# A change to a kernel

A Trainium2 kernel in Tile for eight cores. Each change is traced through the code before it is run; then its result is given, and at the end why.

## The inputs

From the reference program:

~~~python
D_MODEL = 1024
BATCH = 1
SEQ = 2048
DEPTH = 1
HG_HEADS = 4
HG_KDIM = 128
HG_VDIM = 128
HG_WIDTH = HG_HEADS * HG_KDIM
CHUNK = 32
LRU_WIDTH = 512
LRU_BLOCKS = 8
LRU_BLOCK_DIM = LRU_WIDTH // LRU_BLOCKS
CONV_WIDTH = 4
LRU_C = 8.0
D_MIX = HG_WIDTH + LRU_WIDTH
D_IN = 4 * HG_WIDTH + 2 * LRU_WIDTH
D_FF = -(-8 * D_MODEL // (3 * 256)) * 256
EPS = 1e-6
kernel_name = 'hybrid_hgrn2_rglru_parallel_heads'
_drawn_inputs = setup_float32
def setup_float32(seed: int = 0) -> dict:
    key = jax.random.key(0)
    ks = jax.random.split(key, 20)
    f32 = jnp.float32
    nrm = lambda k, shape, scale: (jax.random.normal(k, shape, f32) * scale)
    s_lru = jax.random.uniform(ks[12], (DEPTH, LRU_WIDTH), f32, 0.9, 0.999) ** (1.0 / LRU_C)
    return {
        'x': nrm(ks[0], (BATCH, SEQ, D_MODEL), 1.0),
        'mix_norm_w': 1.0 + nrm(ks[1], (DEPTH, D_MODEL), 0.02),
        'w_in': nrm(ks[2], (DEPTH, D_MODEL, D_IN), D_MODEL ** -0.5),
        'hg_lb': nrm(ks[3], (DEPTH + 1, HG_WIDTH), 0.5),
        'hg_norm_w': 1.0 + nrm(ks[4], (DEPTH, HG_VDIM), 0.02),
        'conv_w': nrm(ks[5], (DEPTH, CONV_WIDTH, LRU_WIDTH), CONV_WIDTH ** -0.5),
        'conv_b': nrm(ks[6], (DEPTH, LRU_WIDTH), 0.02),
        'lru_wa': nrm(ks[7], (DEPTH, LRU_BLOCKS, LRU_BLOCK_DIM, LRU_BLOCK_DIM), LRU_BLOCK_DIM ** -0.5),
        'lru_ba': nrm(ks[8], (DEPTH, LRU_WIDTH), 0.02),
        'lru_wx': nrm(ks[9], (DEPTH, LRU_BLOCKS, LRU_BLOCK_DIM, LRU_BLOCK_DIM), LRU_BLOCK_DIM ** -0.5),
        'lru_bx': nrm(ks[10], (DEPTH, LRU_WIDTH), 0.02),
        'lru_a': jnp.log(s_lru) - jnp.log1p(-s_lru),
        'w_out': nrm(ks[11], (DEPTH, D_MIX, D_MODEL), D_MIX ** -0.5),
        'ffn_norm_w': 1.0 + nrm(ks[13], (DEPTH, D_MODEL), 0.02),
        'w_gate_up': nrm(ks[14], (DEPTH, D_MODEL, 2 * D_FF), D_MODEL ** -0.5),
        'w_down': nrm(ks[15], (DEPTH, D_FF, D_MODEL), D_FF ** -0.5),
        'final_norm_w': 1.0 + nrm(ks[16], (D_MODEL,), 0.02),
    }
def setup_float32(seed=0):
    import zlib
    import numpy as np
    out = dict(_drawn_inputs(seed))
    spreads = {}
    factors = {'mix_norm_w': 3.557,
     'hg_norm_w': 6.789,
     'lru_ba': 29.469,
     'lru_bx': 26.912,
     'ffn_norm_w': 11.897,
     'final_norm_w': 8.159,
     'conv_b': 3.298}
    for name, (base, spread) in spreads.items():
        noise = np.random.default_rng([zlib.crc32(name.encode()), seed]).standard_normal(out[name].shape)
        drawn = base * np.exp(spread * noise) if base else spread * noise
        out[name] = __import__('jax').numpy.asarray(drawn.astype(out[name].dtype))
    for name, factor in factors.items():
        out[name] = (out[name] * factor).astype(out[name].dtype)
    return out
def setup_inputs():
    return {k: jnp.asarray(v).astype(jnp.bfloat16) for k, v in setup_float32(0).items()}
~~~

## The kernel

This version passes the check below.

~~~python
from contextlib import ExitStack
import concourse.bass as bass
from concourse import mybir
from concourse.masks import make_identity
from concourse.replica_groups import get_cc_xor_peer_info
F32 = mybir.dt.float32
BF = mybir.dt.bfloat16
U16 = mybir.dt.uint16
ACT = mybir.ActivationFunctionType
OP = mybir.AluOpType
AX = mybir.AxisListType
GROUP = [list(range(8))]
T = 256
D = 1024
KT = 8
NF = 22
EPS = 1e-6
LNEXP = "natural_log_exp_and_others"
def input_shard_spec():
    return {}
def kernel(tc, ins, outs):
    nc = tc.nc
    out = outs[0]
    x = ins["x"]
    PE, DVE, SC, PL, SP = nc.tensor, nc.vector, nc.scalar, nc.gpsimd, nc.sync
    with (
        tc.tile_pool(name="const", bufs=1) as cst,
        tc.tile_pool(name="wbig", bufs=1) as wbig,
        tc.tile_pool(name="wk", bufs=2) as wk,
        tc.tile_pool(name="ps", bufs=8, space=bass.MemoryType.PSUM) as psp,
        tc.manual_schedule(engines={mybir.EngineType.Activation, mybir.EngineType.PE, mybir.EngineType.DVE, mybir.EngineType.Pool}),
        ExitStack() as mid_stack,
        ExitStack() as mid_cc,
    ):
        ap_ = mid_stack.enter_context(tc.tile_pool(name="mid", bufs=1))
        def ps(shape, dt=F32):
            return psp.tile(shape, dt, tag="ps", name="ps")
        w_in = ins["w_in"][0].rearrange("(k p) n -> p k n", p=128)
        wslot = [wbig.tile([128, KT, 2, 512], BF, name="win%d" % i, tag="big%d" % i) for i in range(3)]
        wl, wf, wi, wq, wgg, wg_ = [wslot[i // 2][:, :, i % 2, :] for i in range(6)]
        SP.dma_start(out=wl[:, 0:4, 0:256], in_=w_in[:, 0:4, 2048:2304])
        pid = SP.partition_id()
        wz = cst.tile([128, 512], BF, name="wz")
        DVE.memset(wz[:], 0.0)
        xt = cst.tile([128, 2, D], BF, name="xt")
        xh = ap_.tile([3, D], BF, name="xh", tag="qt")
        for t in range(2):
            SP.dma_start(out=xt[:, t, :], in_=x[0, bass.ds(pid * T + t * 128, 128), :])
        SP.dma_start(out=xh[:], in_=x[0, bass.ds((pid * T + (2048 - 3)) % 2048, 3), :])
        prm = [cst.tile([36, 128], BF, name="prma"), cst.tile([21, 128], BF, name="prmb")]
        v128 = lambda a: a[:, :].rearrange("l (h p) -> (l h) p", p=128)
        SC.dma_start(out=prm[0][0:8, :], in_=v128(ins["mix_norm_w"]))
        SC.dma_start(out=prm[0][8:16, :], in_=v128(ins["hg_lb"]))
        SC.dma_start(out=prm[0][16:20, :], in_=v128(ins["lru_a"]))
        SC.dma_start(out=prm[0][20:36, :], in_=ins["conv_w"][0].rearrange("t (c p) -> (t c) p", p=128))
        ident = cst.tile([128, 128], BF, name="ident")
        make_identity(nc, ident[:])
        PL.dma_start(out=prm[1][8:12, :], in_=v128(ins["conv_b"]))
        PL.dma_start(out=prm[1][12:16, :], in_=v128(ins["lru_ba"]))
        PL.dma_start(out=prm[1][16:20, :], in_=v128(ins["lru_bx"]))
        PL.dma_start(out=prm[1][20:21, :], in_=ins["hg_norm_w"][:, :])
        PL.dma_start(out=prm[1][0:8, :], in_=v128(ins["ffn_norm_w"]))
        bd = cst.tile([128, 2, 4, 128], BF, name="bd")
        DVE.memset(bd[:], 0.0)
        def load_w(dst, c0):
            for hf in range(2):
                SP.dma_start(out=dst[:, :, hf * 256 : hf * 256 + 256], in_=w_in[:, :, c0 + hf * 256 : c0 + hf * 256 + 256])
        SP.dma_start(out=wl[:, 4:8, 0:256], in_=w_in[:, 4:8, 2048:2304])
        SP.dma_start(out=wl[:, :, 256:512], in_=w_in[:, :, 2304:2560])
        load_w(wf, 512)
        for i, n in enumerate(("lru_wa", "lru_wx")):
            for hf in range(2):
                SP.dma_start(
                    out=bd[64 * hf : 64 * hf + 64, i, :, 64 * hf : 64 * hf + 64],
                    in_=ins[n][0].rearrange("(c two) d e -> two d c e", two=2)[hf],
                )
        load_w(wi, 1024)
        load_w(wq, 0)
        load_w(wgg, 1536)
        load_w(wg_, 2560)
        wo = wbig.tile([128, KT, D], BF, name="wo", tag="big4")
        def load_wo(q):
            c = slice(q * 256, q * 256 + 256)
            return SP.dma_start(out=wo[:, :, c], in_=ins["w_out"][0].rearrange("(k p) n -> p k n", p=128)[:, :, c])
        load_wo(0)
        load_wo(1)
        w_gu = ins["w_gate_up"][0].rearrange("(k p) (two n) -> p k two n", p=128, two=2)
        gu = []
        def load_gu(tl, c):
            n = 512 if c < 5 else 256
            dmas = []
            for u in range(2):
                for hf in range(2):
                    ks = slice(4 * hf, 4 * hf + 4)
                    dmas.append(SP.dma_start(out=tl[:, ks, u, :], in_=w_gu[:, ks, u, c * 512 : c * 512 + n]))
            gu.append(tl)
            return dmas
        def load_gu_big(c):
            return load_gu(wbig.tile([128, KT, 2, 512], BF, name="gu%d" % c, tag="big%d" % (3, 0, 1, 2)[c]), c)
        zer = wz[:, 0:T]
        eps = cst.tile([128, 1], F32, name="eps")
        DVE.memset(eps[:], EPS)
        zcol = cst.tile([128, 1], F32, name="zcol")
        DVE.memset(zcol[:], 0.0)
        tiny = cst.tile([128, 1], F32, name="tiny")
        DVE.memset(tiny[:], 1e-18)
        ones = cst.tile([128, 128], BF, name="ones")
        DVE.memset(ones[:], 1.0 / 128)
        cmask = cst.tile([128, 128], BF, name="cmask")
        PL.memset(cmask[:], 1.0)
        PL.affine_select(out=cmask[:], in_=cmask[:], compare_op=OP.is_ge, fill=0.0, base=0,
                         pattern=[[1, 128]], channel_multiplier=-1)
        cst1 = cst.tile([128, 16, 32], F32, name="cst1")
        DVE.memset(cst1[:], 0.0)
        DVE.memset(cst1[:, :, 0:1], 1.0)
        strip = cst.tile([128, 16], F32, name="strip")
        DVE.memset(strip[:, 0:8], 1.0)
        DVE.memset(strip[:, 8:16], 0.0)
        pidv = DVE.partition_id()
        mj = cst.tile([128, 8], F32, name="mj")
        DVE.tensor_copy(mj[:], strip[:, bass.ds(8 - pidv, 8)])
        nmj = cst.tile([128, 8], F32, name="nmj")
        DVE.tensor_scalar(nmj[:], mj[:], -1.0, 1.0, op0=OP.mult, op1=OP.add)
        KC = ap_.tile([128, 4, 8, 128], BF, name="KC")
        for c in range(3):
            PL.memset(KC[:, c, :, 32 * (c + 1) : 128], 0.0)
        F = ap_.tile([128, 3, 12, 8], F32, name="F")
        PL.memset(F[:], 1.0)
        G = ap_.tile([128, 7, 8], F32, name="G")
        if True:
            SC.preload_act_table_set(LNEXP)
            ss = ap_.tile([128, 4], F32, name="ss")
            rs = cst.tile([128, 2], F32, name="rs")
            PC = cst.tile([128, 57], F32, name="PC")
            def params(i, o, n):
                pcp = ps([128, 64], BF)
                PE.transpose(pcp[:, 0:n], prm[i][:], ident[0:n, 0:n])
                return lambda: DVE.tensor_copy(PC[:, o : o + n], pcp[:, 0:n])
            def warm(n, p=None):
                p = ps([128, 512]) if p is None else p
                for _ in range(n):
                    PE.matmul(p[:], lhsT=zer[:, 0:128], rhs=wz[:], start=True, stop=True)
                return p
            def scaled_T(dst, src, diag, t, w, o, between=None):
                pa, pb, pc = ps([128, 4, 128]), ps([128, 3, 128]), ps([128, 1, 128])
                for k in range(KT):
                    p = pa[:, k, :] if k < 4 else pb[:, k - 4, :] if k < 7 else pc[:, 0, :]
                    PE.matmul(p, lhsT=src[:, k * 128 : k * 128 + 128], rhs=diag[:], start=True, stop=True)
                c = slice(o + 128 * t, o + 128 * t + 128)
                for k0, n, p in ((0, 2, pa[:, 0:2, :]), (2, 2, pa[:, 2:4, :]), (7, 1, pc[:])):
                    if k0 == 2 and between:
                        between()
                    DVE.tensor_tensor(dst[:, k0 : k0 + n, c], p, PC[:, w + k0 : w + k0 + n].unsqueeze(2).to_broadcast([128, n, 128]), op=OP.mult)
                for k in range(4, 7):
                    SC.activation(dst[:, k, c], pb[:, k - 4, :], ACT.Identity, scale=PC[:, w + k : w + k + 1])
            def row_norm(r, s_, b):
                SC.activation(r, s_, ACT.Ln, bias=b, scale=1.0 / D)
                SC.activation(r, r, ACT.Exp, scale=-0.5)
            xnT = ap_.tile([128, KT, 260], BF, name="xnT")
            wp = warm(7)
            mixw = PC[:, 0:8].unsqueeze(2)
            diags = [cst.tile([128, 128], BF, name="diag%d" % t) for t in range(2)]
            tp = ps([128, KT, 4], BF)
            pcopy = params(0, 0, 36)
            warm(1, wp)
            for k in range(KT):
                PE.transpose(tp[:, k, 0:3], xh[:, k * 128 : k * 128 + 128], ident[0:3, 0:3])
            warm(3, wp)
            def diag(t):
                DVE.tensor_scalar(diags[t][:], ident[:], rs[:, t : t + 1], None, op0=OP.mult)
            for t in range(2):
                junk = wk.tile([128, D], BF, name="junk")
                DVE.scalar_tensor_tensor(junk[:, 0:512], xt[:, t, 0:512], 1.0, xt[:, t, 0:512], op0=OP.mult, op1=OP.mult, accum_out=ss[:, 2 * t : 2 * t + 1])
                DVE.tensor_scalar(ss[:, 2 * t : 2 * t + 1], ss[:, 2 * t : 2 * t + 1], 1.0 / D, EPS, op0=OP.mult, op1=OP.add)
                SC.activation(junk[:, 512:D], xt[:, t, 512:D], ACT.Square, accum_out=ss[:, 2 * t + 1 : 2 * t + 2])
                row_norm(rs[:, t : t + 1], ss[:, 2 * t + 1 : 2 * t + 2], ss[:, 2 * t : 2 * t + 1])
            diag(0)
            pcopy()
            xhT = ap_.tile([128, KT, 3], BF, name="xhT")
            DVE.tensor_copy(xhT[:], tp[:, :, 0:3])
            xhq = ap_.tile([128, KT, 3], BF, name="xhq")
            DVE.tensor_tensor(xhq[:], xhT[:], xhT[:], op=OP.mult)
            scaled_T(xnT, xt[:, 0, :], diags[0], 0, 0, 4, lambda: diag(1))
            DVE.tensor_tensor(xhT[:], xhT[:], mixw.to_broadcast([128, 8, 3]), op=OP.mult)
            hp = ps([128, 4])
            hr = ap_.tile([128, 1, 3], F32, name="hr")
            for k in range(KT):
                PE.matmul(hp[:, 0:3], lhsT=ones[:], rhs=xhq[:, k, :], start=k == 0, stop=k == KT - 1)
            SC.activation(hr[:, 0, :], hp[:, 0:3], ACT.Ln, bias=eps[:], scale=0.125)
            SC.activation(hr[:], hr[:], ACT.Exp, scale=-0.5)
            def halo():
                DVE.tensor_scalar(hr[:], hr[:], mj[:, 0:1], None, op0=OP.mult)
                DVE.tensor_tensor(xnT[:, :, 1:4], xhT[:], hr[:].to_broadcast([128, 8, 3]), op=OP.mult)
            scaled_T(xnT, xt[:, 1, :], diags[1], 1, 0, 4, halo)
            xm = lambda k: xnT[:, k, 4:260]
            cdiag = cst.tile([128, 16, 128], BF, name="cdiag")
            for c in range(4):
                for tap in range(4):
                    i = tap * 4 + c
                    PL.tensor_scalar(cdiag[:, i, :], ident[:], PC[:, 20 + i : 21 + i], zcol[:], op0=OP.mult, op1=OP.add)
            lw = cst.tile([128, 24], F32, name="lw")
            h0, h1 = PC[:, 8:12], PC[:, 12:16]
            sp = cst.tile([128, 20], F32, name="sp")
            DVE.tensor_tensor(lw[:, 8:12], h0, h1, op=OP.max)
            DVE.tensor_scalar(sp[:, 0:4], PC[:, 16:20], -1.0, None, op0=OP.mult)
            DVE.tensor_tensor(lw[:, 0:4], h0, lw[:, 8:12], op=OP.subtract)
            DVE.tensor_tensor(lw[:, 4:8], h1, lw[:, 8:12], op=OP.subtract)
            DVE.tensor_tensor(sp[:, 4:8], sp[:, 0:4], PC[:, 16:20], op=OP.max)
            SC.activation(lw[:, 0:8], lw[:, 0:8], ACT.Exp)
            SC.activation(sp[:, 8:12], sp[:, 4:8], ACT.Exp, scale=-1.0)
            SC.activation(sp[:, 8:12], sp[:, 8:12], ACT.Ln, bias=1.0)
            SC.preload_act_table_set("sigmoid_and_others")
            DVE.tensor_tensor(lw[:, 8:12], lw[:, 0:4], lw[:, 4:8], op=OP.add)
            DVE.reciprocal(lw[:, 12:16], lw[:, 8:12])
            lb = cst.tile([128, 8], F32, name="lb")
            DVE.tensor_tensor(lb[:, 0:4], lw[:, 4:8], lw[:, 12:16], op=OP.mult)
            DVE.tensor_scalar(lb[:, 4:8], lb[:, 0:4], -1.0, None, op0=OP.mult)
            DVE.tensor_scalar(sp[:, 4:8], sp[:, 0:4], 0.0, None, op0=OP.max)
            DVE.tensor_tensor(sp[:, 12:16], sp[:, 4:8], sp[:, 8:12], op=OP.add)
            c8 = cst.tile([128, 12], F32, name="c8")
            for i, v in enumerate((8.0, -8.0, -16.0)):
                DVE.tensor_scalar(c8[:, 4 * i : 4 * i + 4], sp[:, 12:16], v, None, op0=OP.mult)
            def proj_fm(w, e0, p, n=2, at=0):
                for e in range(n):
                    for k in range(KT):
                        PE.matmul(p[:, at + e, :], lhsT=w[:, k, (e0 + e) * 128 : (e0 + e + 1) * 128], rhs=xm(k),
                                  start=k == 0, stop=k == KT - 1)
            vt = ap_.tile([128, 2, 512], BF, name="vt")
            def proj_v(t):
                p = ps([128, 512])
                for k in range(KT):
                    PE.matmul(p[:], lhsT=xnT[:, k, 4 + 128 * t : 132 + 128 * t], rhs=wi[:, k, :], start=k == 0, stop=k == KT - 1)
                return p
            lx = ap_.tile([128, 4, 260], BF, name="lx", tag="sq0")
            plx = [ps([128, 260]) for _ in range(4)]
            def proj_lx(c, c0, c1):
                for k in range(KT):
                    PE.matmul(plx[c][:, c0 - 1 : c1 - 1], lhsT=wl[:, k, c * 128 : c * 128 + 128], rhs=xnT[:, k, c0:c1], start=k == 0, stop=k == KT - 1)
            for c0, c1 in ((4, 132), (132, 260), (1, 4)):
                for c in range(2):
                    proj_lx(c, c0, c1)
            for c in range(4):
                if c > 1:
                    proj_lx(c, 1, 260)
                if c < 3:
                    SC.activation(lx[:, c, 1:260], plx[c][:, 0:259], ACT.Identity)
                else:
                    DVE.tensor_copy(lx[:, c, 1:260], plx[c][:, 0:259])
            params(1, 36, 21)()
            xc = ap_.tile([128, 4, T], BF, name="xc", tag="sq1")
            pf = ps([128, 2, T])
            proj_fm(wf, 0, pf, 1, 0)
            for c in range(4):
                p = ps([128, T])
                for tap in range(4):
                    PE.matmul(p[:], lhsT=cdiag[:, tap * 4 + c, :], rhs=lx[:, c, 1 + tap : 1 + tap + T], start=tap == 0, stop=tap == 3)
                if c % 2 == 0:
                    SC.activation(xc[:, c, :], p[:], ACT.Identity, bias=PC[:, 44 + c : 45 + c])
                else:
                    DVE.tensor_scalar(xc[:, c, :], p[:], PC[:, 44 + c : 45 + c], None, op0=OP.add)
            proj_fm(wf, 1, pf, 1, 1)
            sig = ap_.tile([128, 4, T], F32, name="sig", tag="t1")
            SC.activation(sig[:, 0:2, :], pf[:], ACT.Sigmoid, scale=-1.0)
            gps = {}
            for i in range(2):
                for g in range(2):
                    p = gps[i, g] = ps([128, 2, T])
                    for e in range(2):
                        PE.matmul(p[:, e, :], lhsT=bd[:, i, 2 * g + e, :], rhs=xc[:, 2 * g + e, :], start=True, stop=True)
            pf = ps([128, 2, T])
            proj_fm(wf, 2, pf)
            rg = ap_.tile([128, 4, T], F32, name="rg", tag="rg")
            ig = ap_.tile([128, 4, T], BF, name="ig")
            th = ap_.tile([128, 4, T], BF, name="th", tag="t0")
            rsum = ap_.tile([128, 4], F32, name="rsum")
            for c in range(4):
                SC.activation(rg[:, c, :], gps[0, c // 2][:, c % 2, :], ACT.Sigmoid, bias=PC[:, 48 + c : 49 + c], accum_out=rsum[:, c : c + 1])
            for c in range(2):
                SC.activation(th[:, c, :], rg[:, c, :], ACT.Tanh, scale=c8[:, c : c + 1])
            SC.activation(sig[:, 2:4, :], pf[:], ACT.Sigmoid, scale=-1.0)
            for c in range(2, 4):
                SC.activation(th[:, c, :], rg[:, c, :], ACT.Tanh, scale=c8[:, c : c + 1])
            for c in range(4):
                SC.activation(ig[:, c, :], gps[1, c // 2][:, c % 2, :], ACT.Sigmoid, bias=PC[:, 52 + c : 53 + c])
            pv = [proj_v(0), proj_v(1)]
            SC.preload_act_table_set(LNEXP)
            f_ = ap_.tile([128, 4, T], F32, name="f_", tag="t2")
            kk = ap_.tile([128, 4, T], BF, name="kk")
            H = ap_.tile([128, 4, T], F32, name="H", tag="t3")
            eb = ap_.tile([128, 4, T], F32, name="eb")
            KX = ap_.tile([128, 4, T], BF, name="KX", tag="og0")
            kT = ap_.tile([128, 4, 2, 128], BF, name="kT", tag="og1")
            snd = ap_.tile([128, 512], U16, name="snd")
            sndb = ap_.tile([128, 8], U16, name="sndb")
            sndd = ap_.tile([128, 16], U16, name="sndd")
            snddf = sndd[:].bitcast(F32)
            rcv = ap_.tile([128, 8, 512], U16, name="rcv")
            rcvb = ap_.tile([128, 8, 8], U16, name="rcvb")
            rcvd = ap_.tile([128, 8, 16], U16, name="rcvd")
            cc = mid_cc.enter_context(tc.collective(replica_groups=GROUP, shared_outs=[rcv[:], rcvb[:], rcvd[:]], sems=3))
            rsc = ap_.tile([128, 4], F32, name="rsc")
            fl = lambda t_: t_.rearrange("p a b -> p (a b)")
            for g, E in enumerate((PL, DVE)):
                sl = slice(2 * g, 2 * g + 2)
                for h in (2 * g, 2 * g + 1):
                    DVE.tensor_scalar(f_[:, h, :], sig[:, h, :], lb[:, 4 + h : 5 + h], 1.0, op0=OP.mult, op1=OP.add)
                    PL.tensor_scalar(kk[:, h, :], sig[:, h, :], lb[:, h : h + 1], zcol[:], op0=OP.mult, op1=OP.add)
                for h in (2 * g, 2 * g + 1):
                    DVE.tensor_tensor_scan(H[:, h, ::-1], f_[:, h, ::-1], zer, 1.0, op0=OP.mult, op1=OP.add)
                if g == 0:
                    DVE.tensor_tensor_scan(fl(eb[:, sl, :]), fl(cst1[:]), fl(f_[:, sl, :]), 0.0, op0=OP.max, op1=OP.mult)
                E.tensor_tensor(KX[:, sl, 0:255], kk[:, sl, 0:255], H[:, sl, 1:256], op=OP.mult)
                E.tensor_copy(KX[:, sl, 255:256], kk[:, sl, 255:256])
            DVE.tensor_copy(snddf[:, 0:4].unsqueeze(2), H[:, :, 0:1])
            DVE.tensor_tensor(rsc[:], rsum[:], c8[:, 4:8], op=OP.mult)
            SC.activation(snddf[:, 4:8], rsc[:], ACT.Exp)
            PL.tensor_tensor(ig[:], ig[:], xc[:], op=OP.mult)
            incd = cc.remote_dma_broadcast_einops(rcvd[:], sndd[:], remote_sem=cc.sems[2], repeat="R p f -> S p R f")
            tp = ps([128, 4, 2, 128], BF)
            for h in range(4):
                for t in range(2):
                    PE.transpose(tp[:, h, t, :], KX[:, h, 128 * t : 128 * t + 128], ident[:])
            DVE.tensor_copy(vt[:, 0, :], pv[0][:])
            DVE.tensor_copy(vt[:, 1, :], pv[1][:])
            DVE.tensor_copy(kT[:], tp[:])
            sls = [slice(0, 2), slice(2, 4)]
            a_ = ap_.tile([128, 4, T], F32, name="a_")
            u_ = ap_.tile([128, 4, T], BF, name="u_")
            w_ = ap_.tile([128, 4, T], BF, name="w_")
            rln = ap_.tile([128, 4, T], F32, name="rln", tag="t1")
            bin_ = ap_.tile([128, 4, T], BF, name="bin", tag="u_")
            hl = ap_.tile([128, 4, T], F32, name="hl")
            enb = ap_.tile([128, 4, T], BF, name="enb")
            lnb = ap_.tile([128, 4, T], F32, name="lnb", tag="t3")
            for c in range(4):
                SC.activation(a_[:, c, :], rg[:, c, :], ACT.Exp, scale=c8[:, 4 + c : 5 + c])
                PL.tensor_tensor(u_[:, c, :], a_[:, c, :], a_[:, c, :], op=OP.mult)
            for sl in sls:
                SC.activation(lnb[:, sl, :], eb[:, sl, :], ACT.Ln)
                SC.activation(enb[:, sl, :], lnb[:, sl, :], ACT.Exp, scale=-1.0)
                if sl is sls[0]:
                    DVE.tensor_tensor_scan(fl(eb[:, 2:4, :]), fl(cst1[:]), fl(f_[:, 2:4, :]), 0.0, op0=OP.max, op1=OP.mult)
            q_ = ap_.tile([128, 4, T], BF, name="q_")
            qd = ap_.tile([128, 4, T], BF, name="qd")
            sg = ap_.tile([128, 4, T], BF, name="sg")
            gel = ap_.tile([128, 4, T], BF, name="gel")
            def proj_g(w, g):
                p = ps([128, 2, T])
                proj_fm(w, 2 * g, p)
                return p
            pq = [proj_g(wq, 0)]
            p = ps([128, 512])
            for h in range(4):
                for t in range(2):
                    PE.matmul(p[:, h * 128 : h * 128 + 128], lhsT=kT[:, h, t, :], rhs=vt[:, t, h * 128 : h * 128 + 128], start=t == 0, stop=t == 1)
            for sl in sls:
                DVE.scalar_tensor_tensor(w_[:, sl, :], u_[:, sl, :], 1.0, th[:, sl, :], op0=OP.add, op1=OP.mult)
            DVE.tensor_copy(snd[:].bitcast(BF), p[:])
            for sl in sls:
                SC.activation(rln[:, sl, :], w_[:, sl, :], ACT.Ln, bias=tiny[:])
                SC.activation(w_[:, sl, :], rln[:, sl, :], ACT.Exp, scale=0.5)
            pq.append(proj_g(wq, 1))
            for g in range(2):
                SC.activation(q_[:, 2 * g : 2 * g + 2, :], pq[g][:], ACT.Silu)
            for g in range(2):
                p = proj_g(wgg, g)
                SC.activation(sg[:, 2 * g : 2 * g + 2, :], p[:], ACT.Silu)
            pg = [proj_g(wg_, g) for g in range(2)]
            ht = lambda t_, g: t_[:, 2 * g : 2 * g + 2, :].rearrange("p a (t s) -> p (a t) s", t=2)
            Lv = eb[:].rearrange("p a (t c s) -> p (a t) c s", t=2, s=32)
            pre = ap_.tile([128, 8, 5], F32, name="pre")
            KE = ap_.tile([128, 4, 128], BF, name="KE")
            def key_diag(g, eng):
                for c in range(4):
                    r = slice(32 * c, 32 * c + 32)
                    eng.tensor_tensor(KC[:, c, 4 * g : 4 * g + 4, r], ht(kk, g)[:, :, r], ht(enb, g)[:, :, r], op=OP.mult)
            def key_chain(g, eng):
                for c in range(4):
                    n = 32 * (c + 1)
                    hs = slice(4 * g, 4 * g + 4)
                    if c < 3:
                        eng.tensor_tensor(KC[:, c + 1, hs, 0:n], KC[:, c, hs, 0:n], Lv[:, hs, c, 31:32].to_broadcast([128, 4, n]), op=OP.mult)
                    else:
                        hs2 = slice(4 * g, 4 * g + 4, 2)
                        eng.tensor_tensor(KE[:, 2 * g : 2 * g + 2, :], KC[:, 3, hs2, :], Lv[:, hs2, 3, 31:32].to_broadcast([128, 2, n]), op=OP.mult)
                    if g == 0:
                        DVE.tensor_tensor(pre[:, :, c + 1 : c + 2], pre[:, :, c : c + 1], Lv[:, :, c, 31:32], op=OP.mult)
            def weights(rf):
                PL.tensor_tensor(F[:, 0, 0:7, :], rf[:, 1:8, :], mj[:, 1:8].unsqueeze(2).to_broadcast([128, 7, 8]), op=OP.mult)
                PL.tensor_tensor(F[:, 0, 0:7, :], F[:, 0, 0:7, :], nmj[:, 1:8].unsqueeze(2).to_broadcast([128, 7, 8]), op=OP.add)
                PL.tensor_tensor(F[:, 1, 0:7, :], F[:, 0, 0:7, :], F[:, 0, 1:8, :], op=OP.mult)
                PL.tensor_tensor(F[:, 2, 0:7, :], F[:, 1, 0:7, :], F[:, 1, 2:9, :], op=OP.mult)
                PL.tensor_tensor(G[:], F[:, 2, 0:7, :], F[:, 2, 4:11, :], op=OP.mult)
                PL.tensor_tensor(G[:], G[:], mj[:, 0:7].unsqueeze(2).to_broadcast([128, 7, 8]), op=OP.mult)
            inc = cc.remote_dma_broadcast_einops(rcv[:], snd[:], remote_sem=cc.sems[0], repeat="R p f -> S p R f")
            cc.wait_inc(cc.sems[2], incd, acquire=[rcvd[:]])
            weights(rcvd[:].bitcast(F32))
            key_diag(1, PL)
            key_chain(1, PL)
            for g, sl in enumerate(sls):
                DVE.tensor_tensor(bin_[:, sl, :], w_[:, sl, :], ig[:, sl, :], op=OP.mult)
                for c in (2 * g, 2 * g + 1):
                    DVE.tensor_tensor_scan(hl[:, c, :], a_[:, c, :], bin_[:, c, :], 0.0, op0=OP.mult, op1=OP.add)
            DVE.tensor_copy(sndb[:].bitcast(F32).unsqueeze(2), hl[:, :, T - 1 : T])
            incb = cc.remote_dma_broadcast_einops(rcvb[:], sndb[:], remote_sem=cc.sems[1], repeat="R p f -> S p R f")
            trigb = cc.last_trigger
            cc.wait_inc(cc.sems[0], inc, acquire=[rcv[:]])
            cc.wait_inc(cc.sems[1], incb, acquire=[rcvb[:]])
            mid_cc.close()
            sync = mybir.DependencyInfo(mybir.DependencyClass.Sync, mybir.DependencyReason.DATA)
            def behind(d):
                tc.add_manual_dep(d.ins, trigb.ins.name, sync, reason="state exchange first")
            behind(load_wo(2))
            behind(load_wo(3))
            for c in range(4):
                for d in load_gu_big(c):
                    behind(d)
            fnw = cst.tile([128, D], BF, name="fnw")
            SP.dma_start(out=fnw[:], in_=ins["final_norm_w"][:].partition_broadcast(128))
            DVE.memset(pre[:, :, 0:1], 1.0)
            key_diag(0, DVE)
            key_chain(0, DVE)
            AT = ap_.tile([128, 8, 128], BF, name="AT")
            qdv = qd[:].rearrange("p a (t s) -> p (a t) s", t=2)
            qt = ap_.tile([128, 8, 128], BF, name="qt")
            qtv = qt[:].rearrange("p (h t) s -> p h t s", t=2)
            sp_ = []
            for g in range(2):
                sl = slice(2 * g, 2 * g + 2)
                DVE.tensor_tensor(qd[:, sl, :], q_[:, sl, :], eb[:, sl, :], op=OP.mult)
                for h in (2 * g, 2 * g + 1):
                    hs = slice(2 * h, 2 * h + 2)
                    DVE.tensor_tensor(qt[:, hs, :].rearrange("p a (c s) -> p a c s", s=32),
                                      qdv[:, hs, :].rearrange("p a (c s) -> p a c s", s=32),
                                      pre[:, hs, 0:4].unsqueeze(3).to_broadcast([128, 2, 4, 32]), op=OP.mult)
                p = ps([128, 4, 128])
                for i in range(4):
                    ht_ = 4 * g + i
                    for c in range(4):
                        PE.matmul(p[:, i, 32 * c : 32 * c + 32], lhsT=KC[:, c, ht_, :], rhs=qdv[:, ht_, 32 * c : 32 * c + 32], start=True, stop=True)
                sp_.append(p)
            pke = ps([128, 4, 128])
            for h in range(4):
                PE.matmul(pke[:, h, :], lhsT=KE[:, h, :], rhs=qtv[:, h, 1, :], start=True, stop=True)
            AXs = ap_.tile([128, 4, 128], BF, name="AXs")
            mixT = cst.tile([128, 8, T], BF, name="mixT")
            sc0 = ap_.tile([128, 4, 512], BF, name="sc0", tag="rg")
            sc1 = ap_.tile([128, 3, 512], BF, name="sc1", tag="t3")
            scj = lambda j: (sc0, sc1)[j // 4][:, j % 4, :]
            def weigh(j, h):
                hs = slice(h * 128, h * 128 + 128)
                o, i_, w1 = scj(j)[:, hs], rcv[:, j, hs].bitcast(BF), G[:, j, h : h + 1]
                if h == 2 or (h == 1 and j > 3):
                    PL.tensor_scalar(o, i_, w1, zcol[:], op0=OP.mult, op1=OP.add)
                elif h == 0 and j < 5:
                    DVE.tensor_scalar(o, i_, w1, None, op0=OP.mult)
                else:
                    SC.activation(o, i_, ACT.Identity, scale=w1)
            def mask(g):
                DVE.tensor_tensor(AT[:, 4 * g : 4 * g + 4, :], sp_[g][:], cmask[:].unsqueeze(1).to_broadcast([128, 4, 128]), op=OP.mult)
            pS = ps([128, 512])
            oT = [ps([128, 4, 128]) for _ in range(2)]
            def state(j):
                PE.matmul(pS[:], lhsT=ident[:], rhs=scj(j), start=j == 0, stop=j == 6)
            def inside(g):
                for t in range(2):
                    for h in (2 * g, 2 * g + 1):
                        PE.matmul(oT[t][:, h, :], lhsT=vt[:, t, h * 128 : h * 128 + 128], rhs=AT[:, 2 * h + t, :], start=h == 0, stop=False, skip_group_check=True)
            for j in range(7):
                weigh(j, 2)
                weigh(j, 3)
            for j in range(4):
                weigh(j, 1)
            hw = ap_.tile([128, 7, 4], F32, name="hw")
            PL.tensor_tensor(hw[:], G[:, :, 4:8], rcvb[:].bitcast(F32)[:, 0:7, :], op=OP.mult)
            for j in range(4, 7):
                weigh(j, 1)
            qg1 = ap_.tile([128, 4, 128], BF, name="qg1")
            PL.tensor_tensor(qg1[:], qtv[:, :, 1, :], pre[:].rearrange("p (h t) c -> p h t c", t=2)[:, :, 0, 4:5].to_broadcast([128, 4, 128]), op=OP.mult)
            for g in range(2):
                SC.activation(gel[:, 2 * g : 2 * g + 2, :], pg[g][:], ACT.Gelu_apprx_tanh)
            weigh(5, 0)
            weigh(6, 0)
            SC.activation(AXs[:], pke[:], ACT.Identity)
            SC.preload_act_table_set(LNEXP)
            weigh(0, 0)
            mask(0)
            state(0)
            inside(0)
            weigh(1, 0)
            weigh(2, 0)
            mask(1)
            state(1)
            state(2)
            weigh(3, 0)
            weigh(4, 0)
            inside(1)
            for j in range(3, 7):
                state(j)
            for h in range(4):
                PE.matmul(oT[1][:, h, :], lhsT=vt[:, 0, h * 128 : h * 128 + 128], rhs=AXs[:, h, :], start=False, stop=False, skip_group_check=True)
            hin = ap_.tile([128, 4], F32, name="hin")
            DVE.tensor_reduce(hin[:], hw[:].rearrange("p j c -> p c j"), axis=AX.X, op=OP.add)
            Sb = ap_.tile([128, 512], BF, name="Sb")
            def rescan(c):
                DVE.tensor_tensor_scan(hl[:, c, :], a_[:, c, :], bin_[:, c, :], hin[:, c : c + 1], op0=OP.mult, op1=OP.add)
                PL.tensor_tensor(mixT[:, 4 + c, :], hl[:, c, :], gel[:, c, :], op=OP.mult)
            rescan(0)
            for g in range(2):
                sl = slice(256 * g, 256 * g + 256)
                DVE.tensor_copy(Sb[:, sl], pS[:, sl])
            for c in range(1, 4):
                rescan(c)
            for h0 in (0, 2):
                for t in range(2):
                    for h in (h0, h0 + 1):
                        PE.matmul(oT[t][:, h, :], lhsT=Sb[:, h * 128 : h * 128 + 128], rhs=(qtv[:, h, 0, :], qg1[:, h, :])[t], start=False, stop=h == 3, skip_group_check=True)
            op = [ps([128, 512]) for _ in range(4)]
            def out_proj(ks, tiles):
                for k in ks:
                    for i in tiles:
                        t, n = i // 2, i % 2
                        PE.matmul(op[i][:], lhsT=mixT[:, k, 128 * t : 128 * t + 128], rhs=wo[:, k, n * 512 : n * 512 + 512], start=k == 4, stop=k == 3)
            pn, ogs = [], []
            rn = ap_.tile([128, 2, 512], F32, name="rn")
            for t in range(2):
                out_proj((4 + t,), (0, 1))
                out_proj((4 + t,), (2,))
                sq = ap_.tile([128, 512], BF, name="sq%d" % t, tag="sq%d" % t)
                SC.activation(sq[:], oT[t].rearrange("p h s -> p (h s)"), ACT.Square)
                p = ps([128, 512])
                PE.matmul(p[:], lhsT=ones[:], rhs=sq[:], start=True, stop=True)
                pn.append(p)
            out_proj((6, 7), (0, 1, 2))
            for t in range(2):
                SC.activation(rn[:, t, :], pn[t][:], ACT.Ln, bias=eps[:])
                SC.activation(rn[:, t, :], rn[:, t, :], ACT.Exp, scale=-0.5)
            for t in range(2):
                tsl = slice(128 * t, 128 * t + 128)
                og = ap_.tile([128, 4, 128], F32, name="og%d" % t, tag="og%d" % t)
                DVE.scalar_tensor_tensor(og[:], oT[t][:], PC[:, 56:57], sg[:, :, tsl], op0=OP.mult, op1=OP.mult)
                DVE.tensor_tensor(mixT[:, 0:4, tsl], og[:], rn[:, t, :].rearrange("p (h s) -> p h s", h=4), op=OP.mult)
            mid_stack.close()
            ap_ = mid_stack.enter_context(tc.tile_pool(name="late", bufs=1, reuse_waits="tile"))
            for c in (4, 5):
                tl = ap_.tile([128, KT, 2, 512 if c < 5 else 256], BF, name="gu%d" % c)
                load_gu(tl, c)
            w_dn = ins["w_down"][0].rearrange("(k p) n -> p k n", p=128)
            dn = [None] * 3
            for i in (2, 1, 0):
                n = 8 if i < 2 else 6
                if i == 2:
                    tl = ap_.tile([128, n, D], BF, name="dn2")
                else:
                    tl = wbig.tile([128, n, D], BF, name="dn%d" % i, tag="big%d" % (3, 4)[i])
                SP.dma_start(out=tl[:], in_=w_dn[:, 8 * i : 8 * i + n, :])
                dn[i] = tl
            h_ = ap_.tile([128, 2, D], F32, name="h_")
            hnT = ap_.tile([128, KT, T], BF, name="hnT")
            hT = ap_.tile([128, NF, T], BF, name="hT")
            def ffn1(p, j, ts):
                w = gu[j // 4]
                c0 = (j % 4) * 128
                for u in range(2):
                    for k in range(KT):
                        PE.matmul(p[:, u, ts], lhsT=w[:, k, u, c0 : c0 + 128], rhs=hnT[:, k, ts], start=k == 0, stop=k == KT - 1)
            def glu(p, j):
                sgt = wk.tile([128, T], F32, name="sgt")
                SC.activation(sgt[:], p[:, 0, :], ACT.Silu)
                DVE.tensor_tensor(hT[:, j, :], p[:, 1, :], sgt[:], op=OP.mult)
            NJ0 = 4
            pj = []
            def ffn1_first(t, j0, j1):
                for j in range(j0, j1):
                    if t == 0:
                        pj.append(ps([128, 2, T]))
                    ffn1(pj[j], j, slice(128 * t, 128 * t + 128))
                    if t == 1:
                        glu(pj[j], j)
            for i in (0, 1):
                out_proj((0, 1, 2, 3), (i,))
            for i in (2,):
                out_proj((0, 1, 2, 3), (i,))
            out_proj((4, 5, 6, 7), (3,))
            hb = ap_.tile([128, 2, D], BF, name="hb")
            s2s = ap_.tile([128, 4], F32, name="s2s")
            sq_ = lambda t, n: s2s[:, 2 * t + n : 2 * t + n + 1]
            def resid(t, n):
                nsl = slice(n * 512, n * 512 + 512)
                DVE.tensor_tensor(h_[:, t, nsl], op[2 * t + n][:], xt[:, t, nsl], op=OP.add)
                PL.tensor_copy(hb[:, t, nsl], h_[:, t, nsl])
            def square(t, n):
                junk = wk.tile([128, D], BF, name="junk")
                SC.activation(junk[:, 0:512], h_[:, t, n * 512 : n * 512 + 512], ACT.Square, accum_out=sq_(t, n))
            def half(t):
                DVE.tensor_scalar(sq_(t, 0), sq_(t, 0), 1.0 / D, EPS, op0=OP.mult, op1=OP.add)
            def diag2(t):
                row_norm(rs[:, t : t + 1], sq_(t, 1), sq_(t, 0))
                diag(t)
            for n in range(2):
                resid(0, n)
                square(0, n)
            half(0)
            diag2(0)
            out_proj((0,), (3,))
            resid(1, 0)
            scaled_T(hnT, hb[:, 0, :], diags[0], 0, 36, 0)
            out_proj((1, 2, 3), (3,))
            resid(1, 1)
            square(1, 0)
            square(1, 1)
            half(1)
            diag2(1)
            ffn1_first(0, 0, 3)
            scaled_T(hnT, hb[:, 1, :], diags[1], 1, 36, 0)
            ffn1_first(0, 3, NJ0)
            ffn1_first(1, 0, NJ0)
            for j in range(NJ0, NF):
                p = ps([128, 2, T])
                ffn1(p, j, slice(0, T))
                glu(p, j)
            SC.preload_act_table_set(LNEXP)
            orc = [[ap_.tile([128, n, D], BF, name="orc%d%d" % (t, n)) for n in (3, 4)] for t in range(2)]
            orr = [ap_.tile([128, n, 1], F32, name="orr%d" % n) for n in (3, 4)]
            every = [o[:] for o in (*orc[0], *orc[1], *orr)]
            for o in (*orc[1], *orr):
                PL.memset(o[:], 0.0)
            outv = out[0].rearrange("(r t p) d -> t p r d", r=8, t=2)
            def store(t, r0, n, src):
                with tc.If(pid == 0):
                    SP.dma_start(out=outv[t][:, r0 : r0 + n, :], in_=src)
            with tc.collective(replica_groups=GROUP, shared_outs=every, sems=5) as cc:
                cc.wait_entry_barrier(synchronizes=every)
                def to_rank0(t, dst, src, last=False, sends=1):
                    for arm in tc.SwitchCoreId([mybir.EngineType.Pool], n=256):
                        rank = arm.logical % 8
                        peer = [get_cc_xor_peer_info(arm.logical - rank + r, r, node_id_4=arm.node_id_4) for r in range(8)]
                        bits = [q.peer_dma_mask.bit_count() for q in peer]
                        if rank:
                            g = rank // 4
                            cc.remote_dma(dst[g][:, rank - (1, 4)[g]], src, remote_sem=cc.sems[2 * t + g], pid=peer[rank].peer_pid,
                                          routing_id=peer[rank].peer_routing_id, dma_engine_mask=peer[rank].peer_dma_mask,
                                          local_sem=cc.sems[4])
                            if last:
                                cc.wait_inc(cc.sems[4], 5 * bits[rank], block_collective=True)
                        elif sends:
                            for g, rs_ in enumerate(((1, 2, 3), (4, 5, 6, 7))):
                                acq = [orc[t][g][:]] + ([orr[g][:]] if t else [])
                                cc.wait_inc(cc.sems[2 * t + g], sends * sum(bits[r] for r in rs_), acquire=acq)
                def ffn2(t, c0, n, s2):
                    nsl = slice(c0, c0 + n)
                    p = ps([128, 512])
                    for j in range(NF):
                        PE.matmul(p[:, 0:n], lhsT=hT[:, j, 128 * t : 128 * t + 128], rhs=dn[j // 8][:, j % 8, nsl], start=j == 0, stop=j == NF - 1)
                    DVE.tensor_tensor(h_[:, t, nsl], p[:, 0:n], h_[:, t, nsl], op=OP.add)
                    junk = wk.tile([128, D], BF, name="junk")
                    SC.activation(junk[:, 0:n], h_[:, t, nsl], ACT.Square, accum_out=s2)
                s2 = wk.tile([128, 2], F32, name="s2")
                r2 = wk.tile([128, 1], F32, name="r2")
                for n in range(2):
                    ffn2(0, n * 512, 512, s2[:, n : n + 1])
                DVE.tensor_tensor(r2[:], s2[:, 0:1], s2[:, 1:2], op=OP.add)
                SC.activation(r2[:], r2[:], ACT.Ln, bias=eps[:], scale=1.0 / D)
                SC.activation(r2[:], r2[:], ACT.Exp, scale=-0.5)
                ob = ap_.tile([128, D], BF, name="ob")
                DVE.scalar_tensor_tensor(ob[:], h_[:, 0, :], r2[:], fnw[:], op0=OP.mult, op1=OP.mult)
                to_rank0(0, [o[:] for o in orc[0]], ob[:])
                store(0, 0, 1, ob[:].unsqueeze(1))
                store(0, 1, 3, orc[0][0][:])
                store(0, 4, 4, orc[0][1][:])
                s3 = ap_.tile([128, 4], F32, name="s3")
                own = ap_.tile([128, D], BF, name="own")
                for i, (c0, n) in enumerate(((0, 512), (512, 384), (896, 128))):
                    nsl = slice(c0, c0 + n)
                    ffn2(1, c0, n, s3[:, i : i + 1])
                    DVE.tensor_tensor(own[:, nsl], h_[:, 1, nsl], fnw[:, nsl], op=OP.mult)
                    to_rank0(1, [o[:, :, nsl] for o in orc[1]], own[:, nsl], sends=0)
                    if i == 1:
                        DVE.tensor_tensor(s3[:, 3:4], s3[:, 0:1], s3[:, 1:2], op=OP.add)
                        DVE.tensor_scalar(s3[:, 3:4], s3[:, 3:4], 1.0 / D, EPS, op0=OP.mult, op1=OP.add)
                r3 = ap_.tile([128, 1], F32, name="r3")
                SC.activation(r3[:], s3[:, 2:3], ACT.Ln, bias=s3[:, 3:4], scale=1.0 / D)
                SC.activation(r3[:], r3[:], ACT.Exp, scale=-0.5)
                to_rank0(1, [o[:] for o in orr], r3[:], last=True, sends=4)
                own1 = ap_.tile([128, 1, D], BF, name="own1")
                DVE.tensor_scalar(own1[:, 0, :], own[:], r3[:], None, op0=OP.mult)
                store(1, 0, 1, own1[:])
                for g, r0, nr in ((0, 0, 1), (0, 1, 2), (1, 0, 2), (1, 2, 2)):
                    for r in range(r0, r0 + nr):
                        row, sc_ = orc[1][g][:, r, :], orr[g][:, r, :]
                        if r == r0 + 1:
                            SC.activation(row, row, ACT.Identity, scale=sc_)
                        else:
                            DVE.tensor_scalar(row, row, sc_, None, op0=OP.mult)
                    store(1, (1, 4)[g] + r0, nr, orc[1][g][:, r0 : r0 + nr, :])
~~~

## The check

Each version is built for the chip and then run in the instruction-level simulator with its race detector on. The run must end, and the outputs must be finite and agree with the reference within bounds. A version can fail by a data race, a semaphore race, a deadlock, NaN or inf, wrong values, a read of memory that it has not written, or a refusal by the build. The simulator fills memory that was never written with NaN and refuses most reads of bytes that still belong to an earlier tile. Tile gives a tile its slot at its first write; tiles of one tag take their slots in the order in which the code first writes them, while other ready work may be reordered; a deadlock over slots is found when the kernel is built. The race detector takes semaphore waits and drains, with what follows from them, as order. Queue order serves between TensorE's matmuls and transposes, except in the row-tile case below; on another engine it does not order a compute instruction's write after an earlier compute instruction's read, whatever the distance. It also counts as data races, when nothing orders them, two engines on one PSUM bank and 32-partition quadrant, reads included; two matmuls from different row tiles of one tiling mode into one bank and quadrant; and two Pool instructions in which different Q7 cores both read or both write the same 16 partitions, the cores being counted from each operand's start partition. A wait on an engine's compute instruction covers its earlier compute instructions. Most reads of SBUF or PSUM bytes last written under another tensor's name are refused, padding included.

## Change 1, to the kernel above

~~~diff
--- before.py
+++ after.py
@@ -38,8 +38,8 @@
         w_in = ins["w_in"][0].rearrange("(k p) n -> p k n", p=128)
         wslot = [wbig.tile([128, KT, 2, 512], BF, name="win%d" % i, tag="big%d" % i) for i in range(3)]
         wl, wf, wi, wq, wgg, wg_ = [wslot[i // 2][:, :, i % 2, :] for i in range(6)]
-        SP.dma_start(out=wl[:, 0:4, 0:256], in_=w_in[:, 0:4, 2048:2304])
         pid = SP.partition_id()
+        SC.dma_start(out=wl[:, 0:4, 0:256], in_=w_in[:, 0:4, 2048:2304])
         wz = cst.tile([128, 512], BF, name="wz")
         DVE.memset(wz[:], 0.0)
         xt = cst.tile([128, 2, D], BF, name="xt")
@@ -82,8 +82,6 @@
         def load_wo(q):
             c = slice(q * 256, q * 256 + 256)
             return SP.dma_start(out=wo[:, :, c], in_=ins["w_out"][0].rearrange("(k p) n -> p k n", p=128)[:, :, c])
-        load_wo(0)
-        load_wo(1)
         w_gu = ins["w_gate_up"][0].rearrange("(k p) (two n) -> p k two n", p=128, two=2)
         gu = []
         def load_gu(tl, c):
@@ -157,7 +155,7 @@
                 SC.activation(r, s_, ACT.Ln, bias=b, scale=1.0 / D)
                 SC.activation(r, r, ACT.Exp, scale=-0.5)
             xnT = ap_.tile([128, KT, 260], BF, name="xnT")
-            wp = warm(7)
+            wp = warm(8)
             mixw = PC[:, 0:8].unsqueeze(2)
             diags = [cst.tile([128, 128], BF, name="diag%d" % t) for t in range(2)]
             tp = ps([128, KT, 4], BF)
@@ -192,12 +190,8 @@
                 DVE.tensor_scalar(hr[:], hr[:], mj[:, 0:1], None, op0=OP.mult)
                 DVE.tensor_tensor(xnT[:, :, 1:4], xhT[:], hr[:].to_broadcast([128, 8, 3]), op=OP.mult)
             scaled_T(xnT, xt[:, 1, :], diags[1], 1, 0, 4, halo)
+            params(1, 36, 21)()
             xm = lambda k: xnT[:, k, 4:260]
-            cdiag = cst.tile([128, 16, 128], BF, name="cdiag")
-            for c in range(4):
-                for tap in range(4):
-                    i = tap * 4 + c
-                    PL.tensor_scalar(cdiag[:, i, :], ident[:], PC[:, 20 + i : 21 + i], zcol[:], op0=OP.mult, op1=OP.add)
             lw = cst.tile([128, 24], F32, name="lw")
             h0, h1 = PC[:, 8:12], PC[:, 12:16]
             sp = cst.tile([128, 20], F32, name="sp")
@@ -231,7 +225,7 @@
                 for k in range(KT):
                     PE.matmul(p[:], lhsT=xnT[:, k, 4 + 128 * t : 132 + 128 * t], rhs=wi[:, k, :], start=k == 0, stop=k == KT - 1)
                 return p
-            lx = ap_.tile([128, 4, 260], BF, name="lx", tag="sq0")
+            lx = ap_.tile([128, 259], BF, name="lx", tag="sq0")
             plx = [ps([128, 260]) for _ in range(4)]
             def proj_lx(c, c0, c1):
                 for k in range(KT):
@@ -242,22 +236,19 @@
             for c in range(4):
                 if c > 1:
                     proj_lx(c, 1, 260)
-                if c < 3:
-                    SC.activation(lx[:, c, 1:260], plx[c][:, 0:259], ACT.Identity)
-                else:
-                    DVE.tensor_copy(lx[:, c, 1:260], plx[c][:, 0:259])
-            params(1, 36, 21)()
+                if c == 1:
+                    SC.activation(lx[:], plx[c][:, 0:259], ACT.Identity)
             xc = ap_.tile([128, 4, T], BF, name="xc", tag="sq1")
             pf = ps([128, 2, T])
             proj_fm(wf, 0, pf, 1, 0)
-            for c in range(4):
-                p = ps([128, T])
-                for tap in range(4):
-                    PE.matmul(p[:], lhsT=cdiag[:, tap * 4 + c, :], rhs=lx[:, c, 1 + tap : 1 + tap + T], start=tap == 0, stop=tap == 3)
-                if c % 2 == 0:
-                    SC.activation(xc[:, c, :], p[:], ACT.Identity, bias=PC[:, 44 + c : 45 + c])
-                else:
-                    DVE.tensor_scalar(xc[:, c, :], p[:], PC[:, 44 + c : 45 + c], None, op0=OP.add)
+            cacc = ap_.tile([128, 4, T], F32, name="cacc", tag="rg")
+            for E, c in ((PL, 1), (DVE, 0), (DVE, 2), (DVE, 3)):
+                src = lx if c == 1 else plx[c]
+                E.tensor_scalar(cacc[:, c, :], src[:, 0:T], PC[:, 20 + c : 21 + c], PC[:, 44 + c : 45 + c], op0=OP.mult, op1=OP.add)
+                for tap in range(1, 4):
+                    o = cacc[:, c, :] if tap < 3 else xc[:, c, :]
+                    w = PC[:, 20 + 4 * tap + c : 21 + 4 * tap + c]
+                    E.scalar_tensor_tensor(o, src[:, tap : tap + T], w, cacc[:, c, :], op0=OP.mult, op1=OP.add)
             proj_fm(wf, 1, pf, 1, 1)
             sig = ap_.tile([128, 4, T], F32, name="sig", tag="t1")
             SC.activation(sig[:, 0:2, :], pf[:], ACT.Sigmoid, scale=-1.0)
@@ -316,6 +307,11 @@
             SC.activation(snddf[:, 4:8], rsc[:], ACT.Exp)
             PL.tensor_tensor(ig[:], ig[:], xc[:], op=OP.mult)
             incd = cc.remote_dma_broadcast_einops(rcvd[:], sndd[:], remote_sem=cc.sems[2], repeat="R p f -> S p R f")
+            sync = mybir.DependencyInfo(mybir.DependencyClass.Sync, mybir.DependencyReason.DATA)
+            def behind(d, trig):
+                tc.add_manual_dep(d.ins, trig.ins.name, sync, reason="state exchange first")
+            for q in range(2):
+                behind(load_wo(q), cc.last_trigger)
             tp = ps([128, 4, 2, 128], BF)
             for h in range(4):
                 for t in range(2):
@@ -407,16 +403,13 @@
             cc.wait_inc(cc.sems[0], inc, acquire=[rcv[:]])
             cc.wait_inc(cc.sems[1], incb, acquire=[rcvb[:]])
             mid_cc.close()
-            sync = mybir.DependencyInfo(mybir.DependencyClass.Sync, mybir.DependencyReason.DATA)
-            def behind(d):
-                tc.add_manual_dep(d.ins, trigb.ins.name, sync, reason="state exchange first")
-            behind(load_wo(2))
-            behind(load_wo(3))
+            for q in (2, 3):
+                behind(load_wo(q), trigb)
             for c in range(4):
                 for d in load_gu_big(c):
-                    behind(d)
+                    behind(d, trigb)
             fnw = cst.tile([128, D], BF, name="fnw")
-            SP.dma_start(out=fnw[:], in_=ins["final_norm_w"][:].partition_broadcast(128))
+            behind(SP.dma_start(out=fnw[:], in_=ins["final_norm_w"][:].partition_broadcast(128)), trigb)
             DVE.memset(pre[:, :, 0:1], 1.0)
             key_diag(0, DVE)
             key_chain(0, DVE)
@@ -450,12 +443,14 @@
             def weigh(j, h):
                 hs = slice(h * 128, h * 128 + 128)
                 o, i_, w1 = scj(j)[:, hs], rcv[:, j, hs].bitcast(BF), G[:, j, h : h + 1]
-                if h == 2 or (h == 1 and j > 3):
-                    PL.tensor_scalar(o, i_, w1, zcol[:], op0=OP.mult, op1=OP.add)
-                elif h == 0 and j < 5:
+                if h == 0 and j < 5:
                     DVE.tensor_scalar(o, i_, w1, None, op0=OP.mult)
                 else:
                     SC.activation(o, i_, ACT.Identity, scale=w1)
+            def weigh_pool(i, h):
+                hs, n = slice(h * 128, h * 128 + 128), 4 - i
+                js = slice(4 * i, 4 * i + n)
+                PL.tensor_tensor((sc0, sc1)[i][:, :, hs], rcv[:, js, hs].bitcast(BF), G[:, js, h : h + 1].to_broadcast([128, n, 128]), op=OP.mult)
             def mask(g):
                 DVE.tensor_tensor(AT[:, 4 * g : 4 * g + 4, :], sp_[g][:], cmask[:].unsqueeze(1).to_broadcast([128, 4, 128]), op=OP.mult)
             pS = ps([128, 512])
@@ -466,15 +461,13 @@
                 for t in range(2):
                     for h in (2 * g, 2 * g + 1):
                         PE.matmul(oT[t][:, h, :], lhsT=vt[:, t, h * 128 : h * 128 + 128], rhs=AT[:, 2 * h + t, :], start=h == 0, stop=False, skip_group_check=True)
+            for i in range(2):
+                weigh_pool(i, 2)
+                weigh_pool(i, 1)
             for j in range(7):
-                weigh(j, 2)
                 weigh(j, 3)
-            for j in range(4):
-                weigh(j, 1)
             hw = ap_.tile([128, 7, 4], F32, name="hw")
             PL.tensor_tensor(hw[:], G[:, :, 4:8], rcvb[:].bitcast(F32)[:, 0:7, :], op=OP.mult)
-            for j in range(4, 7):
-                weigh(j, 1)
             qg1 = ap_.tile([128, 4, 128], BF, name="qg1")
             PL.tensor_tensor(qg1[:], qtv[:, :, 1, :], pre[:].rearrange("p (h t) c -> p h t c", t=2)[:, :, 0, 4:5].to_broadcast([128, 4, 128]), op=OP.mult)
             for g in range(2):
~~~

### Trace

1. The hunks, in order.
 - The first `wl` load moves from SP to SC, after `partition_id`.
 - `load_wo(0)` and `load_wo(1)` leave their early place.
 - `warm(7)` becomes `warm(8)`.
 - `params(1, 36, 21)()` moves up and `cdiag` goes (4096 bytes per partition).
 - `lx` becomes `[128, 259]`, tag sq0, holding only c=1.
 - The conv leaves PE: new tile `cacc`, tag rg, with DVE reading PSUM `plx` and Pool reading `lx`.
 - `sync` and `behind` move up; `wo` halves 0 and 1 wait on the first trigger; `fnw` also waits on `trigb`.
 - Weighing of heads 1 and 2 becomes `weigh_pool`, four Pool instructions into `sc0` and `sc1`.

2. `SC.dma_start(out=wl[:, 0:4, 0:256], ...)`. ACT is an HWDGE issuer, and the load is plain with no cast. Columns 256:512 and k 4:8 still come from SP, so the bytes are disjoint. Different queues give no order, but the readers are `proj_lx` matmuls, which Tile makes wait on each writer of `wl`. `warm(8)` adds one matmul into the same `wp` tile from the zeroed `wz`; nothing reads its value.

3. `params` moved. `prm[1]` rows 0..20 are written by five Pool DMAs issued near the start, before any Pool work that depends on PE. The copy fills PC 36..56. Conv bias is row 8+c, hence column 44+c, and `PC[:, 44 + c : 45 + c]` now has its writer earlier in the code. The `pcp` slot is freed by the DVE copy that follows it directly.

4. Conv indices. `proj_lx(c, c0, c1)` writes `plx[:, c0-1 : c1-1]`: 4..132 gives 3:131, 132..260 gives 131:259, 1..4 gives 0:3. Together they cover 0:259. For c≥2, one call covers 0:259. The old code copied that to `lx[1:260]` and read `1+tap : 1+tap+256`. The new reads are `tap : tap+256`, which at tap 0 is 0:256 and at tap 3 is 3:259. No column outside 0:259 is read.

5. Conv weights. The old index was `20 + tap*4 + c`; the new one is `20 + c` for tap 0 and `20 + 4*tap + c` after. For c=3 and tap=3 both give 35, the last of the 16 columns 20..35. Tap 0 computes src·w+bias, taps 1 and 2 add into `cacc`, and tap 3 writes `xc`. The sum is the same, with fp32 partials and, for three channels, no bf16 rounding of the source. `cacc[:, c, :]` is written by tap 0 before tap 1 reads it.

6. Operand legality. For c=0, 2, 3 DVE has one PSUM tensor (`plx`) and one SBUF tensor (`cacc`), within the limit of one PSUM tensor input that the Trainium skill gives in PSUM — Partial Sum Buffer. For c=1 `src = lx`, so Pool touches only SBUF. Pointer scalars come from fp32 PC. Is `scalar_tensor_tensor` accepted on Pool? The printed code uses it only on DVE, and the Trainium skill does not say. Mixed bf16 and fp32 tensor inputs on Pool already occur in `key_chain(1, PL)`. This remains a small unknown about the builder. In-place `cacc` has input and output at identical addresses, element for element.

7. Tag rg, one slot: cacc, rg, sc0, first written in that order. `rg` is first written by SC's sigmoid, which must wait for the last `cacc` readers: Pool tap 3 of c=1 and DVE tap 3 of c=3. Can either be waiting on that sigmoid? Pool c=1 needs `lx`, an earlier SC instruction. DVE c=2 and c=3 need `plx`, from PE instructions that precede the gates. No edge points back, and all three tiles are 4096 bytes. Tag sq0 is now 518 bytes for `lx` and 1024 for the later `sq0`; the slot takes the maximum.

8. PSUM slots, eight. Live at the gates: four `plx`, one `pf`, then four `gps`, nine in all. The SC copy `lx[:]` frees `plx[1]` first, and it depends on nothing later, so eight suffice. DVE's conv then frees 0, 2 and 3, and `sig` frees `pf`. The first gate matmul needs `xc` 0 and 1, whose DVE and Pool work depends only on earlier instructions. The second `pf` and the `pv` tiles use those released banks. No cycle. Each tile occupies its own bank, so DVE reading `plx[0]` while PE writes `pf` is not a shared bank; PE's writes and DVE's reads of the same `plx` are ordered by Tile.

9. `behind(load_wo(q), cc.last_trigger)`. The trigger is that of `incd`, a Pool instruction already issued in the code. It needs `sndd`, from DVE and SC, which need `wf`, `wl` and `bd` loads but no `wo`. SP stalled on it therefore starves nothing the trigger needs, the six input weight blocks preceding it. The same Sync edge form already served `trigb`. `wo` remains the first writer of tag big4, with `dn1` after it; its readers in `out_proj` come much later. Plain SP DMAs inside an open collective already occur in `store`. `fnw` behind `trigb` is read only near the end.

10. `weigh_pool`. i=0: n=4, js=0:4, target `sc0[:, :, hs]` shape [128,4,128]. i=1: n=3, js=4:7, target `sc1` [128,3,128]. `G[:, js, h:h+1]` is [128,n,1], broadcast along the last dimension. Same factor G[j,h] and same source as before. Coverage: heads 1 and 2 by Pool, head 3 by seven `weigh(j, 3)`, head 0 by `weigh(5,0)`, `weigh(6,0)` and 0..4. All 28 blocks are written before `state(j)` reads `scj(j)`.

11. Are `sc0` and `sc1` taken safely? Their first writers are now Pool's `weigh_pool(0, 2)` and `weigh_pool(1, 2)`; the slots wait for `rg`'s readers (tanh and `a_`) and `lnb`'s (`enb`), early SC instructions. SC's `weigh(j, 3)` then writes disjoint columns. Pool's `G` comes from `weights`, before it in the code, and `rcv` is acquired by `cc.wait_inc(cc.sems[0], inc, acquire=[rcv[:]])`. Consecutive Pool instructions here keep every core on its own partitions, and Tile supplies the waits.

12. Weighing. No fault follows from the printed lines. The riskiest new access is reuse of the rg slot by `cacc` together with the longer-lived `plx` banks. It closes with the release waits of step 7 and the early `SC.activation(lx[:], plx[c][:, 0:259], ACT.Identity)`. The residual doubt is builder acceptance of the Pool `scalar_tensor_tensor`. The forecast is a pass.

Verdict before the run: it passes the check (chance of passing: 82 in 100).

### Result

The version was refused by the build.

~~~text
ValueError: I-396: Engine Pool is invalid for TensorScalarPtr instruction. Must be DVE. A scalar_tensor_tensor runs only on the Vector engine (DVE), and the compiler refuses the program. Use nc.vector.scalar_tensor_tensor
~~~

## Trying a fix

Step 6 left open this: I-396 refuses the loop's `E.scalar_tensor_tensor` where `E` is `PL`, for c=1, taps 1 to 3; DVE's nine calls are legal. Pool's share needs the same sum from instructions it already runs: `tensor_scalar` with `zcol`, then `tensor_tensor`, through an fp32 tile that fits in `cdiag`'s freed bytes.

~~~diff
--- before.py
+++ after.py
@@ -243,4 +243,5 @@
             proj_fm(wf, 0, pf, 1, 0)
             cacc = ap_.tile([128, 4, T], F32, name="cacc", tag="rg")
+            ctmp = cst.tile([128, T], F32, name="ctmp")
             for E, c in ((PL, 1), (DVE, 0), (DVE, 2), (DVE, 3)):
                 src = lx if c == 1 else plx[c]
@@ -249,5 +250,9 @@
                     o = cacc[:, c, :] if tap < 3 else xc[:, c, :]
                     w = PC[:, 20 + 4 * tap + c : 21 + 4 * tap + c]
-                    E.scalar_tensor_tensor(o, src[:, tap : tap + T], w, cacc[:, c, :], op0=OP.mult, op1=OP.add)
+                    if c == 1:
+                        PL.tensor_scalar(ctmp[:], src[:, tap : tap + T], w, zcol[:], op0=OP.mult, op1=OP.add)
+                        PL.tensor_tensor(o, ctmp[:], cacc[:, c, :], op=OP.add)
+                    else:
+                        DVE.scalar_tensor_tensor(o, src[:, tap : tap + T], w, cacc[:, c, :], op0=OP.mult, op1=OP.add)
             proj_fm(wf, 1, pf, 1, 1)
             sig = ap_.tile([128, 4, T], F32, name="sig", tag="t1")
~~~

Every `scalar_tensor_tensor` now runs on DVE, and Pool's channel uses two instruction kinds that the kernel already gives it. `ctmp` takes 1024 bytes per partition where `cdiag` gave back 4096. Its three rewrites follow Pool reads, which Tile orders by waits. No new slot tag is shared. The build stopped early, so a fault in the early `wo` loads or the `cacc` reuse could still be hidden; a pass is likelier. Chance of passing: 83 in 100.

The patched version passed the check.

The run confirms the refusal's cause and passes the whole patched version, which was not run on a chip; no hunk was tested alone. The patch cures the fault for the check and keeps Pool's share of the convolution, at the cost of three more Pool instructions and the `ctmp` tile. The forecast's "three rewrites" is false: `ctmp` is written three times, so only two writes follow a read. Its "early `wo` loads" is also wrong: the change moves `load_wo(0)` and `load_wo(1)` later, behind the trigger of `incd`.

## Why change 1 failed

The rule is a pairing of instruction and engine, and it comes from the message: `scalar_tensor_tensor` builds on DVE alone, whatever the shapes, dtypes and addresses. Before the change PE did the convolution and Pool only prepared `cdiag` for it by `PL.tensor_scalar`, so these lines never asked Pool for the fused form.

On a chip. The build refuses this version, so no program exists and nothing reaches a chip.

The trace in hindsight. Step 6 asked the right question, "Is `scalar_tensor_tensor` accepted on Pool?", and then left it as "a small unknown about the builder". Step 12 carried that doubt into a pass at 82. Mixed dtypes in `key_chain(1, PL)` bear on another instruction, `tensor_tensor`, and support nothing here. In the kernel before the change every `scalar_tensor_tensor` is on DVE (`junk`, `w_`, `og`, `ob`), while Pool's multiply-add work uses `tensor_scalar` and `tensor_tensor`. That made this the one new engine and instruction pairing in the diff, a warning though not a proof.

Step 12 also misplaces the risk: it calls the reuse of the rg slot by `cacc` the riskiest new access. The patched version keeps that reuse and the `wo` loads behind the first trigger, and it passed. Step 1 has a smaller slip: `load_wo(q)` loads 256 of the 1024 columns, so q = 0 and q = 1 are quarters of `wo`, not halves. Step 8 has another: the first gate matmul reads `xc` channel 0 alone, and channel 1 is read by the second matmul into the same tile. No failure followed from either.

To carry over. When a change moves an instruction to another engine through a loop variable such as `E`, check each method called on it against that engine; `scalar_tensor_tensor` is refused on Pool, although `tensor_scalar` and `tensor_tensor` build there.
